# A small extra transfer from rel_bias into a widened index tile, queued among the first loads on the sync engine

A Trainium2 kernel in Tile, reviewed for correctness before it was run.

## The reference

~~~python
import numpy as np
def setup_inputs():
    B, H, S = (2, 8, 2112)
    max_rel = 16
    return {'logits': np.random.randn(B, H, S, S).astype(np.float32), 'rel_bias': np.random.randn(H, 2 * max_rel + 1).astype(np.float32)}
def reference(logits, rel_bias):
    B, H, S, _ = logits.shape
    max_rel = 16
    pos = np.arange(S)
    rel = pos[:, None] - pos[None, :]
    rel_clipped = np.clip(rel, -max_rel, max_rel) + max_rel
    bias = rel_bias[:, rel_clipped].copy()
    logits = logits + bias[None, :, :, :]
    logits = logits - logits.max(axis=-1, keepdims=True)
    exp = np.exp(logits)
    return (exp / exp.sum(axis=-1, keepdims=True)).astype(np.float32)
import numpy as _np_drawn
_drawn = setup_inputs
def setup_inputs():
    _np_drawn.random.seed(92544728)
    return _drawn()
~~~

## The kernel before

This version passed the check below.

~~~python
from contextlib import ExitStack
import concourse.bass as bass
import concourse.tile as tile
from concourse import bass_utils, mybir
from concourse._compat import with_exitstack
FP32 = mybir.dt.float32
I32 = mybir.dt.int32
ACTF = mybir.ActivationFunctionType
ALU = mybir.AluOpType
ENG = mybir.EngineType
@with_exitstack
def kernel_body(
    ctx: ExitStack,
    tc: tile.TileContext,
    logits: bass.AP,
    rel_bias: bass.AP,
    out: bass.AP,
):
    nc = tc.nc
    P = 128
    B, H, S, S2 = logits.shape
    assert S == S2
    MR = 16
    W = 2 * MR + 1
    RP = H * S // P
    NB = S // RP
    assert NB * RP == S and RP * P == H * S and P // NB == H
    FW = S + RP - 1
    BIG = 3.0e38
    NBUF = 4
    R = 6
    M = NBUF // B
    G = M * R
    K = RP // G
    assert K * G == RP
    SW = S + G - 1
    DV = 4
    io = ctx.enter_context(tc.tile_pool(name="io", bufs=1))
    X = [io.tile([P, R * S], FP32, tag=f"X{b}", name=f"X{b}") for b in range(NBUF)]
    F2 = io.tile([P, SW + 1], FP32, tag="F2", name="F2")
    pid = io.tile([P, 2], I32, tag="pid", name="pid")
    own = io.tile([P, W + 2 * NB + 1], FP32, tag="own", name="own")
    rbK, rest, reg = own[:, 0:W], own[:, W : W + NB], own[:, W + NB : W + 2 * NB + 1]
    nmax = io.tile([P, NBUF * R], FP32, tag="nmax", name="nmax")
    tot = io.tile([P, NBUF * R], FP32, tag="tot", name="tot")
    rec = io.tile([P, NBUF * R], FP32, tag="rec", name="rec")
    num = rec[:, 0 : NB + 1]
    ps = ctx.enter_context(tc.tile_pool(name="ps", bufs=1, space=bass.MemoryType.PSUM))
    F = ps.tile([P, 2560], FP32, tag="F", name="F")
    Z = ps.tile([P, 512], FP32, tag="Z", name="Z")
    zc = [0]
    def small(n):
        zc[0] += 16 * -(-n // 16)
        return Z[:, zc[0] - 16 * -(-n // 16) : zc[0] - 16 * -(-n // 16) + n]
    eq, lt = (small(NB) for _ in range(2))
    hsel = small(H)
    le, gt = (small(NB + 1) for _ in range(2))
    qh = small(2)
    def view(t, offset, dims):
        return bass.AP(tensor=t.tensor, offset=t.offset + offset, ap=[[list(t.ap[0])[0], P]] + dims)
    def rows(t, k, m):
        return bass.AP(
            tensor=t.tensor, offset=t.offset + (m // M) * (H * S * S) + (m % M) * R * S + k * (G * S), ap=[[RP * S, P], [1, R * S]],
        )
    with tc.tile_critical(no_gpsimd_drain=True):
        ld = [nc.alloc_semaphore(f"ld{b}") for b in range(NBUF)]
        st = [nc.alloc_semaphore(f"st{b}") for b in range(NBUF)]
        added = nc.alloc_semaphore("added")
        expd = nc.alloc_semaphore("expd")
        scaled = nc.alloc_semaphore("scaled")
        inv = nc.alloc_semaphore("inv")
        inv2 = nc.alloc_semaphore("inv2")
        rb = nc.alloc_semaphore("rb")
        zero = nc.alloc_semaphore("zero")
        idx = nc.alloc_semaphore("idx")
        dve = nc.alloc_semaphore("dve")
        def take(eng, sem, n):
            eng.wait_ge(sem, n).then_inc(sem, -n)
        def load(k, m):
            nc.sync.dma_start(out=X[m][:, :], in_=rows(logits, k, m)).then_inc(ld[m], 16)
        def store(k, m):
            take(nc.scalar, scaled, R)
            nc.scalar.dma_start(out=rows(out, k, m), in_=X[m][:, :]).then_inc(st[m], 16)
        for m in range(NBUF):
            load(0, m)
        with nc.Fori(0, K - 1, 1, engines=[ENG.SP]) as k:
            for m in range(NBUF):
                take(nc.sync, st[m], 16)
                load(k + 1, m)
        for m in range(NBUF):
            take(nc.sync, st[m], 16)
        v = nc.vector
        done = [0]
        def then(ins):
            done[0] += 1
            ins.then_inc(dve, 1)
        def settle():
            take(v, dve, done[0])
            done[0] = 0
        Q = 32
        step = list(F2.ap[0])[0]
        T = F2[:, 0 : H * W]
        v.memset(T, 0.0).then_inc(zero, 1)
        nc.scalar.wait_ge(zero, 1)
        nc.scalar.dma_start(
            out=bass.AP(tensor=F2.tensor, offset=F2.offset, ap=[[Q * step, P // Q], [1, H * W]]),
            in_=bass.AP(tensor=rel_bias.tensor, offset=rel_bias.offset, ap=[[0, P // Q], [1, H * W]]),
        ).then_inc(rb, 16)
        nc.gpsimd.iota(pid[:, :], pattern=[[0, 2]], base=0, channel_multiplier=1).then_inc(idx, 1)
        nc.gpsimd.iota(
            num, pattern=[[1, NB + 1]], base=0, channel_multiplier=0,
            allow_small_or_imprecise_dtypes=True,
        ).then_inc(idx, 1)
        v.wait_ge(idx, 2)
        then(v.tensor_scalar(out=pid[:, 0:1], in0=pid[:, 0:1], scalar1=NB - 1, scalar2=None, op0=ALU.bitwise_and))
        then(v.tensor_scalar(out=pid[:, 1:2], in0=pid[:, 1:2], scalar1=4, scalar2=H - 1,
                             op0=ALU.logical_shift_right, op1=ALU.bitwise_and))
        settle()
        then(v.tensor_copy(out=qh, in_=pid[:, :]))
        settle()
        q, h = qh[:, 0:1], qh[:, 1:2]
        for o, n, s, op in ((eq, NB, q, ALU.is_equal), (lt, NB, q, ALU.is_lt), (hsel, H, h, ALU.is_equal),
                            (le, NB + 1, q, ALU.is_le), (gt, NB + 1, q, ALU.is_gt)):
            then(v.tensor_scalar(out=o, in0=num[:, 0:n], scalar1=s, scalar2=None, op0=op))
        v.wait_ge(rb, 16)
        then(v.stream_shuffle(out=T, in_=T, mask=[0] * Q))
        settle()
        heads = view(F2, H * W, [[W, H], [1, W]])
        then(v.tensor_tensor(out=heads, in0=view(F2, 0, [[W, H], [1, W]]), in1=view(hsel, 0, [[1, H], [0, W]]),
                             op=ALU.mult))
        settle()
        then(v.tensor_reduce(out=rbK, in_=view(F2, H * W, [[1, W], [W, H]]), axis=mybir.AxisListType.X, op=ALU.add))
        settle()
        low, high = rbK[:, W - 1 : W], rbK[:, 0:1]
        C0 = RP - 1 - MR
        bands = view(F, C0, [[RP, NB], [1, W]])
        then(v.tensor_scalar(out=rest, in0=lt, scalar1=low, scalar2=None, op0=ALU.mult))
        then(v.tensor_scalar(out=reg, in0=le, scalar1=low, scalar2=None, op0=ALU.mult))
        settle()
        then(v.scalar_tensor_tensor(out=rest, in0=gt[:, 0:NB], scalar=high, in1=rest, op0=ALU.mult, op1=ALU.add))
        then(v.scalar_tensor_tensor(out=reg, in0=gt, scalar=high, in1=reg, op0=ALU.mult, op1=ALU.add))
        then(v.tensor_tensor(out=bands, in0=view(eq, 0, [[1, NB], [0, W]]), in1=view(rbK, W - 1, [[0, NB], [-1, W]]),
                             op=ALU.mult))
        settle()
        then(v.tensor_tensor(out=bands, in0=bands, in1=view(rest, 0, [[1, NB], [0, W]]), op=ALU.add))
        then(v.tensor_copy(out=view(F, C0 + W, [[RP, NB - 1], [1, RP - W]]),
                           in_=view(reg, 1, [[1, NB - 1], [0, RP - W]])))
        then(v.tensor_copy(out=F[:, 0:C0], in_=reg[:, 0:1].to_broadcast([P, C0])))
        last = C0 + W + (NB - 1) * RP
        then(v.tensor_copy(out=F[:, last:FW], in_=reg[:, NB : NB + 1].to_broadcast([P, FW - last])))
        settle()
        def window(k):
            then(v.tensor_copy(out=F2[:, 0:SW], in_=F[:, bass.ds(RP - G - k * G, SW)]))
            settle()
        def row(m, i):
            return X[m][:, i * S : (i + 1) * S]
        def col(t, m, i, n=1):
            c = m * R + i
            return t[:, c : c + n]
        def add(m):
            take(v, ld[m], 16)
            for i in range(R):
                x = G - 1 - (m % M) * R - i
                v.tensor_tensor_reduce(
                    out=row(m, i), in0=row(m, i), in1=F2[:, x : x + S],
                    scale=-1.0, scalar=BIG, op0=ALU.add, op1=ALU.min, accum_out=col(nmax, m, i),
                ).then_inc(added, 1)
        def exps(m):
            for i in range(R):
                if i < R - 1:
                    nc.scalar.wait_ge(added, i + 1)
                else:
                    take(nc.scalar, added, R)
                nc.scalar.activation(
                    out=row(m, i), in_=row(m, i), func=ACTF.Exp, scale=-1.0, bias=col(nmax, m, i),
                    accum_out=col(tot, m, i),
                ).then_inc(expd, 1)
        def scale_one(m, i):
            v.tensor_scalar_mul(out=row(m, i), in0=row(m, i), scalar1=col(rec, m, i)).then_inc(scaled, 1)
        def scale(m):
            v.wait_ge(expd, DV)
            v.reciprocal(out=col(rec, m, 0, DV), in_=col(tot, m, 0, DV)).then_inc(inv, 1)
            take(v, inv, 1)
            for i in range(DV // 2):
                scale_one(m, i)
            take(v, expd, R)
            v.reciprocal(out=col(rec, m, DV, R - DV), in_=col(tot, m, DV, R - DV)).then_inc(inv2, 1)
            for i in range(DV // 2, DV):
                scale_one(m, i)
        def scale_rest(m):
            take(nc.scalar, inv2, 1)
            for i in range(DV, R):
                nc.scalar.activation(
                    out=row(m, i), in_=row(m, i), func=ACTF.Copy, scale=col(rec, m, i),
                ).then_inc(scaled, 1)
        with nc.Fori(0, K, 1, engines=[ENG.DVE]) as k:
            window(k)
            for m in range(NBUF):
                add(m)
                scale(m)
        with nc.Fori(0, K, 1, engines=[ENG.Activation]) as k:
            for m in range(NBUF):
                exps(m)
                scale_rest(m)
                store(k, m)
_INS = ['logits', 'rel_bias']
_OUTS = [((2, 8, 2112, 2112), 'float32')]
def kernel(**inputs):
    import numpy as _np
    import concourse.bacc as _bacc
    import concourse.tile as _tile
    from concourse import mybir as _mybir
    from concourse.bass_utils import run_bass_kernel_spmd as _run
    nc = _bacc.Bacc("TRN2", target_bir_lowering=False, num_devices=1)
    arrays, args = {}, []
    for name in _INS:
        a = _np.ascontiguousarray(inputs[name])
        if a.dtype.kind in "iu":
            a = a.astype(_np.int64)
        arrays[f"in_{name}_dram"] = a
        args.append(nc.dram_tensor(f"in_{name}_dram", a.shape, _mybir.dt.from_np(a.dtype), kind="ExternalInput").ap())
    for i, (shape, dtype) in enumerate(_OUTS):
        dt = _mybir.dt.from_np(_np.dtype(dtype))
        args.append(nc.dram_tensor(f"out_{i}_dram", shape, dt, kind="ExternalOutput").ap())
    with _tile.TileContext(nc) as tc:
        kernel_body(tc, *args)
    r = _run(nc, [arrays], core_ids=[0])
    got = tuple(r.results[0][f"out_{i}_dram"] for i in range(len(_OUTS)))
    return got[0]
~~~

## The change

The change widens `pid` from two to three int32 columns and uses the new column as the landing place of a tiny transfer of eight words from `rel_bias`. The transfer is queued on SP between the third and fourth initial block loads and has its own semaphore, `tk`. The index set-up on GpSimd and VectorE is narrowed to the first two columns, so the bias band, the softmax loops and the stores are meant to work as before. The aim is to alter the opening DMA sequence without changing the result.

~~~diff
--- before.py
+++ after.py
@@ -37,9 +37,9 @@
     DV = 4
     io = ctx.enter_context(tc.tile_pool(name="io", bufs=1))
     X = [io.tile([P, R * S], FP32, tag=f"X{b}", name=f"X{b}") for b in range(NBUF)]
     F2 = io.tile([P, SW + 1], FP32, tag="F2", name="F2")
-    pid = io.tile([P, 2], I32, tag="pid", name="pid")
+    pid = io.tile([P, 3], I32, tag="pid", name="pid")
     own = io.tile([P, W + 2 * NB + 1], FP32, tag="own", name="own")
     rbK, rest, reg = own[:, 0:W], own[:, W : W + NB], own[:, W + NB : W + 2 * NB + 1]
     nmax = io.tile([P, NBUF * R], FP32, tag="nmax", name="nmax")
     tot = io.tile([P, NBUF * R], FP32, tag="tot", name="tot")
@@ -72,8 +72,9 @@
         inv2 = nc.alloc_semaphore("inv2")
         rb = nc.alloc_semaphore("rb")
         zero = nc.alloc_semaphore("zero")
         idx = nc.alloc_semaphore("idx")
+        tk = nc.alloc_semaphore("tk")
         dve = nc.alloc_semaphore("dve")
         def take(eng, sem, n):
             eng.wait_ge(sem, n).then_inc(sem, -n)
         def load(k, m):
@@ -81,8 +82,12 @@
         def store(k, m):
             take(nc.scalar, scaled, R)
             nc.scalar.dma_start(out=rows(out, k, m), in_=X[m][:, :]).then_inc(st[m], 16)
         for m in range(NBUF):
+            if m == 3:
+                nc.sync.dma_start(out=pid[0:8, 2:3], in_=bass.AP(
+                    tensor=rel_bias.tensor, offset=rel_bias.offset, ap=[[1, 8], [1, 1]],
+                ).bitcast(I32)).then_inc(tk, 16)
             load(0, m)
         with nc.Fori(0, K - 1, 1, engines=[ENG.SP]) as k:
             for m in range(NBUF):
                 take(nc.sync, st[m], 16)
@@ -105,9 +110,9 @@
         nc.scalar.dma_start(
             out=bass.AP(tensor=F2.tensor, offset=F2.offset, ap=[[Q * step, P // Q], [1, H * W]]),
             in_=bass.AP(tensor=rel_bias.tensor, offset=rel_bias.offset, ap=[[0, P // Q], [1, H * W]]),
         ).then_inc(rb, 16)
-        nc.gpsimd.iota(pid[:, :], pattern=[[0, 2]], base=0, channel_multiplier=1).then_inc(idx, 1)
+        nc.gpsimd.iota(pid[:, 0:2], pattern=[[0, 2]], base=0, channel_multiplier=1).then_inc(idx, 1)
         nc.gpsimd.iota(
             num, pattern=[[1, NB + 1]], base=0, channel_multiplier=0,
             allow_small_or_imprecise_dtypes=True,
         ).then_inc(idx, 1)
@@ -115,9 +120,9 @@
         then(v.tensor_scalar(out=pid[:, 0:1], in0=pid[:, 0:1], scalar1=NB - 1, scalar2=None, op0=ALU.bitwise_and))
         then(v.tensor_scalar(out=pid[:, 1:2], in0=pid[:, 1:2], scalar1=4, scalar2=H - 1,
                              op0=ALU.logical_shift_right, op1=ALU.bitwise_and))
         settle()
-        then(v.tensor_copy(out=qh, in_=pid[:, :]))
+        then(v.tensor_copy(out=qh, in_=pid[:, 0:2]))
         settle()
         q, h = qh[:, 0:1], qh[:, 1:2]
         for o, n, s, op in ((eq, NB, q, ALU.is_equal), (lt, NB, q, ALU.is_lt), (hsel, H, h, ALU.is_equal),
                             (le, NB + 1, q, ALU.is_le), (gt, NB + 1, q, ALU.is_gt)):
~~~

## The check

The check is the build for the chip, then a run in the instruction-level simulator with its race detector on. The run must end, and the outputs must be finite and agree with the reference within bounds. The ways it can end:

A. it passes
B. a data race: two accesses to the same memory (SBUF, PSUM or DRAM) that nothing orders, a PSUM bank conflict among them
C. a semaphore race: a wait that different increments can meet, or an increment or clear that is not ordered with a wait and can change what the wait sees
D. deadlock or hang: instructions wait on each other for ever, whether the build finds the cycle, the simulator stops, or the run times out
E. NaN or inf turns up in an output or on the way
F. wrong values: finite, but they differ from the reference by more than the check allows
G. a read of memory that was never written or still holds another tile's data, or an access out of bounds
H. the build refuses the kernel: no space, an operand or instruction that the hardware rules do not allow, or a check of the builder such as low-precision accumulation
I. the chip stops the program with an error

## The review, before the run

**Least trusted place: the new DMA and `tk`.** `nc.sync.dma_start(out=pid[0:8, 2:3], ...).then_inc(tk, 16)` is issued once, before `load(0, 3)`. Nothing waits on `tk`, and nothing reads `pid[:, 2]`. Two questions follow: does the write conflict with another access, and does an unobserved increment conflict with a wait or clear?

**Memory conflict on `pid`.**
- The tile is now 12 bytes per partition. The DMA writes bytes 8–11 on partitions 0–7.
- The GpSimd iota is now `pid[:, 0:2]`, bytes 0–7.
- The two VectorE ops touch `pid[:, 0:1]` and `pid[:, 1:2]`, bytes 0–3 and 4–7.
- The copy into `qh` reads `pid[:, 0:2]`.
- No access still uses `pid[:, :]`, which would have overlapped the unordered DMA and read unwritten bytes on partitions 8–127.
- Neighbouring columns used at once by different engines already pass. VectorE writes `col(nmax, m, i+1)` while ScalarE reads `col(nmax, m, i)`, and there, in SBUF, column separation is enough for the detector.

**Semaphore `tk`.** It receives one increment of 16, with no wait and no clear in the kernel. No wait can be met by the wrong increment. A nonzero final value is not new: `rb` ends at 16, `zero` at 1 and `idx` at 2. The difference is that some engine observed those three. If the tail cleared kernel-allocated semaphores, `tk` would be the one with an unordered increment. No such clear appears in this code. About 20 semaphores are allocated.

**Other semaphores.**
- `ld[m]` gets one load per trip: one prologue load plus K-1 = 10 from the SP loop. That matches 11 takes on VectorE.
- `st[m]` gets 11 stores, taken 10 times in the loop and once after it.
- `added`, `expd` and `scaled` each get R = 6 increments per block and are taken at 6.
- The new transfer shares none of these, and SP issues it without blocking, so no cycle arises. `load(0, 3)` is only queued slightly later.

**Build rules.**
- The source is viewed as int32 by `.bitcast(I32)`, so both sides have one dtype. The Trainium skill's DMA page reserves casting transfers for GpSimd; this one does not cast, so SP may issue it.
- The source pattern `[[1, 8], [1, 1]]` and the destination `[8, 1]` have equal shapes. The last dimension has step 1. Partitions come from dim 0 only, and addresses are 4-byte aligned.
- The source reads words 0–7 of 8 × 33 = 264, so it is in bounds.
- An increment of 16 is a permitted one.

**Space.**
- X takes 4 × 6 × 2112 × 4 = 202752 bytes per partition. F2 takes 2124 × 4 = 8496, padded to 8512.
- `own` takes 288 padded, and `nmax`, `tot` and `rec` take 96 each.
- `pid` goes from 8 to 12 bytes and stays in one 32-byte unit.
- The total is about 211872 bytes, below about 208 KiB. PSUM is untouched.

**Uninitialised reads.** `pid[8:128, 2]` is never written and never read. The first two columns are fully written by the iota, and `v.wait_ge(idx, 2)` precedes their first use.

**Slot reuse.** Every pool has `bufs=1` and every tag is distinct, so no later tile takes `pid`'s bytes while the small transfer may be in flight.

**Values.** `qh` still receives the two columns through `pid[:, 0:2]`, now with a row stride of three words. `q`, `h`, the masks, the bands and F are therefore unchanged. The softmax code is unchanged. The eight words are raw bits in an int32 column that never enters arithmetic, so they cannot produce NaN.

The dead transfer is odd, but it is isolated in bytes, semaphore and dataflow. The remaining doubt is a builder or detector rule about a DMA that nobody waits for.

Chances: A 84%, B 3%, C 5%, D 1%, E 0.5%, F 1%, G 1%, H 4%, I 0.5%.

Forecast: A

## The result

The version failed with a semaphore race.

~~~text
SemaphoreRace: The program ends on core 0 but no engine of the core is ordered after these semaphore increments. Wait for each on core 0 before the program ends (a plain Pool drain also waits for Pool's own DMAs):
  semaphore $116 tk: SP (I-78) (incremented it to 16)
~~~

## The repair

A later version passed the same check. Against the failing version:

~~~diff
--- before.py
+++ after.py
@@ -22,23 +22,24 @@
     assert S == S2
     MR = 16
     W = 2 * MR + 1
-    RP = H * S // P
+    RP = B * H * S // P
     NB = S // RP
-    assert NB * RP == S and RP * P == H * S and P // NB == H
+    assert NB * RP == S and NB & (NB - 1) == 0 and P // NB == B * H
     FW = S + RP - 1
     BIG = 3.0e38
-    NBUF = 4
-    R = 6
-    M = NBUF // B
-    G = M * R
+    NBUF = 3
+    R = 7
+    G = NBUF * R
     K = RP // G
-    assert K * G == RP
+    TAIL = (6, 4, 2)
+    TG = sum(TAIL)
+    assert K * G + TG == RP and len(TAIL) == NBUF
     SW = S + G - 1
-    DV = 4
+    ACT_ROWS = 2
     io = ctx.enter_context(tc.tile_pool(name="io", bufs=1))
     X = [io.tile([P, R * S], FP32, tag=f"X{b}", name=f"X{b}") for b in range(NBUF)]
     F2 = io.tile([P, SW + 1], FP32, tag="F2", name="F2")
-    pid = io.tile([P, 3], I32, tag="pid", name="pid")
+    pid = io.tile([P, 2], I32, tag="pid", name="pid")
     own = io.tile([P, W + 2 * NB + 1], FP32, tag="own", name="own")
     rbK, rest, reg = own[:, 0:W], own[:, W : W + NB], own[:, W + NB : W + 2 * NB + 1]
     nmax = io.tile([P, NBUF * R], FP32, tag="nmax", name="nmax")
@@ -58,10 +59,8 @@
     qh = small(2)
     def view(t, offset, dims):
         return bass.AP(tensor=t.tensor, offset=t.offset + offset, ap=[[list(t.ap[0])[0], P]] + dims)
-    def rows(t, k, m):
-        return bass.AP(
-            tensor=t.tensor, offset=t.offset + (m // M) * (H * S * S) + (m % M) * R * S + k * (G * S), ap=[[RP * S, P], [1, R * S]],
-        )
+    def rows(t, first, n):
+        return bass.AP(tensor=t.tensor, offset=t.offset + first * S, ap=[[RP * S, P], [1, n * S]])
     with tc.tile_critical(no_gpsimd_drain=True):
         ld = [nc.alloc_semaphore(f"ld{b}") for b in range(NBUF)]
         st = [nc.alloc_semaphore(f"st{b}") for b in range(NBUF)]
@@ -73,25 +72,25 @@
         rb = nc.alloc_semaphore("rb")
         zero = nc.alloc_semaphore("zero")
         idx = nc.alloc_semaphore("idx")
-        tk = nc.alloc_semaphore("tk")
         dve = nc.alloc_semaphore("dve")
         def take(eng, sem, n):
             eng.wait_ge(sem, n).then_inc(sem, -n)
-        def load(k, m):
-            nc.sync.dma_start(out=X[m][:, :], in_=rows(logits, k, m)).then_inc(ld[m], 16)
-        def store(k, m):
-            take(nc.scalar, scaled, R)
-            nc.scalar.dma_start(out=rows(out, k, m), in_=X[m][:, :]).then_inc(st[m], 16)
-        for m in range(NBUF):
-            if m == 3:
-                nc.sync.dma_start(out=pid[0:8, 2:3], in_=bass.AP(
-                    tensor=rel_bias.tensor, offset=rel_bias.offset, ap=[[1, 8], [1, 1]],
-                ).bitcast(I32)).then_inc(tk, 16)
-            load(0, m)
+        def load(first, m, n):
+            nc.sync.dma_start(out=X[m][:, 0 : n * S], in_=rows(logits, first, n)).then_inc(ld[m], 16)
+        def store(first, m, n):
+            take(nc.scalar, scaled, n)
+            nc.scalar.dma_start(out=rows(out, first, n), in_=X[m][:, 0 : n * S]).then_inc(st[m], 16)
+        def tail(m):
+            return K * G + sum(TAIL[:m]), m, TAIL[m]
+        for m in range(NBUF):
+            load(m * R, m, R)
         with nc.Fori(0, K - 1, 1, engines=[ENG.SP]) as k:
             for m in range(NBUF):
                 take(nc.sync, st[m], 16)
-                load(k + 1, m)
+                load((k + 1) * G + m * R, m, R)
+        for m in range(NBUF):
+            take(nc.sync, st[m], 16)
+            load(*tail(m))
         for m in range(NBUF):
             take(nc.sync, st[m], 16)
         v = nc.vector
@@ -111,17 +110,17 @@
             out=bass.AP(tensor=F2.tensor, offset=F2.offset, ap=[[Q * step, P // Q], [1, H * W]]),
             in_=bass.AP(tensor=rel_bias.tensor, offset=rel_bias.offset, ap=[[0, P // Q], [1, H * W]]),
         ).then_inc(rb, 16)
-        nc.gpsimd.iota(pid[:, 0:2], pattern=[[0, 2]], base=0, channel_multiplier=1).then_inc(idx, 1)
+        nc.gpsimd.iota(pid[:, :], pattern=[[0, 2]], base=0, channel_multiplier=1).then_inc(idx, 1)
         nc.gpsimd.iota(
             num, pattern=[[1, NB + 1]], base=0, channel_multiplier=0,
             allow_small_or_imprecise_dtypes=True,
         ).then_inc(idx, 1)
         v.wait_ge(idx, 2)
         then(v.tensor_scalar(out=pid[:, 0:1], in0=pid[:, 0:1], scalar1=NB - 1, scalar2=None, op0=ALU.bitwise_and))
-        then(v.tensor_scalar(out=pid[:, 1:2], in0=pid[:, 1:2], scalar1=4, scalar2=H - 1,
+        then(v.tensor_scalar(out=pid[:, 1:2], in0=pid[:, 1:2], scalar1=NB.bit_length() - 1, scalar2=H - 1,
                              op0=ALU.logical_shift_right, op1=ALU.bitwise_and))
         settle()
-        then(v.tensor_copy(out=qh, in_=pid[:, 0:2]))
+        then(v.tensor_copy(out=qh, in_=pid[:, :]))
         settle()
         q, h = qh[:, 0:1], qh[:, 1:2]
         for o, n, s, op in ((eq, NB, q, ALU.is_equal), (lt, NB, q, ALU.is_lt), (hsel, H, h, ALU.is_equal),
@@ -154,60 +153,72 @@
         last = C0 + W + (NB - 1) * RP
         then(v.tensor_copy(out=F[:, last:FW], in_=reg[:, NB : NB + 1].to_broadcast([P, FW - last])))
         settle()
-        def window(k):
-            then(v.tensor_copy(out=F2[:, 0:SW], in_=F[:, bass.ds(RP - G - k * G, SW)]))
+        def window(first, n):
+            then(v.tensor_copy(out=F2[:, 0 : S + n - 1], in_=F[:, bass.ds(RP - n - first, S + n - 1)]))
             settle()
         def row(m, i):
             return X[m][:, i * S : (i + 1) * S]
         def col(t, m, i, n=1):
             c = m * R + i
             return t[:, c : c + n]
-        def add(m):
+        def add(m, n, x):
             take(v, ld[m], 16)
-            for i in range(R):
-                x = G - 1 - (m % M) * R - i
+            for i in range(n):
                 v.tensor_tensor_reduce(
-                    out=row(m, i), in0=row(m, i), in1=F2[:, x : x + S],
+                    out=row(m, i), in0=row(m, i), in1=F2[:, x - i : x - i + S],
                     scale=-1.0, scalar=BIG, op0=ALU.add, op1=ALU.min, accum_out=col(nmax, m, i),
                 ).then_inc(added, 1)
-        def exps(m):
-            for i in range(R):
-                if i < R - 1:
+        def exps(m, n):
+            for i in range(n):
+                if i < n - 1:
                     nc.scalar.wait_ge(added, i + 1)
                 else:
-                    take(nc.scalar, added, R)
+                    take(nc.scalar, added, n)
                 nc.scalar.activation(
                     out=row(m, i), in_=row(m, i), func=ACTF.Exp, scale=-1.0, bias=col(nmax, m, i),
                     accum_out=col(tot, m, i),
                 ).then_inc(expd, 1)
+        def share(n):
+            return max(1, n - ACT_ROWS)
         def scale_one(m, i):
             v.tensor_scalar_mul(out=row(m, i), in0=row(m, i), scalar1=col(rec, m, i)).then_inc(scaled, 1)
-        def scale(m):
-            v.wait_ge(expd, DV)
-            v.reciprocal(out=col(rec, m, 0, DV), in_=col(tot, m, 0, DV)).then_inc(inv, 1)
+        def scale(m, n):
+            d = share(n)
+            v.wait_ge(expd, d)
+            v.reciprocal(out=col(rec, m, 0, d), in_=col(tot, m, 0, d)).then_inc(inv, 1)
             take(v, inv, 1)
-            for i in range(DV // 2):
+            for i in range(d // 2):
                 scale_one(m, i)
-            take(v, expd, R)
-            v.reciprocal(out=col(rec, m, DV, R - DV), in_=col(tot, m, DV, R - DV)).then_inc(inv2, 1)
-            for i in range(DV // 2, DV):
+            take(v, expd, n)
+            v.reciprocal(out=col(rec, m, d, n - d), in_=col(tot, m, d, n - d)).then_inc(inv2, 1)
+            for i in range(d // 2, d):
                 scale_one(m, i)
-        def scale_rest(m):
+        def scale_rest(m, n):
             take(nc.scalar, inv2, 1)
-            for i in range(DV, R):
+            for i in range(share(n), n):
                 nc.scalar.activation(
                     out=row(m, i), in_=row(m, i), func=ACTF.Copy, scale=col(rec, m, i),
                 ).then_inc(scaled, 1)
         with nc.Fori(0, K, 1, engines=[ENG.DVE]) as k:
-            window(k)
+            window(k * G, G)
             for m in range(NBUF):
-                add(m)
-                scale(m)
+                add(m, R, G - 1 - m * R)
+                scale(m, R)
+        window(K * G, TG)
+        for m in range(NBUF):
+            first, _, n = tail(m)
+            add(m, n, RP - 1 - first)
+            scale(m, n)
         with nc.Fori(0, K, 1, engines=[ENG.Activation]) as k:
             for m in range(NBUF):
-                exps(m)
-                scale_rest(m)
-                store(k, m)
+                exps(m, R)
+                scale_rest(m, R)
+                store(k * G + m * R, m, R)
+        for m in range(NBUF):
+            first, _, n = tail(m)
+            exps(m, n)
+            scale_rest(m, n)
+            store(first, m, n)
 _INS = ['logits', 'rel_bias']
 _OUTS = [((2, 8, 2112, 2112), 'float32')]
 def kernel(**inputs):
~~~

## Which parts matter

Each of these was run through the same check:

- only the part of the repair at lines 114 to 124 (from `nc.gpsimd.iota(pid[:, 0:2], pattern=[[0, 2]], base=0, channel_multipli`) of the failing version: was refused by the build ("AssertionError: tensor_copy free size mismatch: AP[0] has 2 elements per partition, AP[1] has 3 elements per partition /   line 231, in kernel: kernel_body(tc, *args) /   line 124, in kernel_body: then(v.tensor_copy(out=qh, in_=pid[:, :]))")
- the repair without its part at lines 114 to 124 (from `nc.gpsimd.iota(pid[:, 0:2], pattern=[[0, 2]], base=0, channel_multipli`) of the failing version: gave wrong values ("output 0 (2, 8, 2112, 2112): relative error 7.716e-01 (under 2e-2 is asked for); farthest at (0, 3, 130, 123): 0.0032328320667147636 for 0.24640317261219025")

## Why

**The fault.** Two added statements make it. `tk = nc.alloc_semaphore("tk")` creates a semaphore. The transfer into `pid[0:8, 2:3]` ends in `.then_inc(tk, 16)`. No `wait_ge` or `take` on `tk` exists on any engine.

**How the message arises.** The Python branch `if m == 3` is true once, so SP issues the transfer once, between `load(0, 2)` and `load(0, 3)`. Its completion raises `tk` to 16, which is the value in the message: `semaphore $116 tk: SP (I-78) (incremented it to 16)`. At program end the detector asks whether any engine is ordered after such a transfer's increment. For `tk` none is.

**Why the other transfers do not cover it.**
- Each of them is observed. `ld[m]` is taken by VectorE in `add`. `st[m]` is taken by SP, 10 times per buffer in the loop and once in the closing `take(nc.sync, st[m], 16)`. `rb` is met by `v.wait_ge(rb, 16)`.
- A wait on a later load from SP does not help: VectorE takes `ld[3]` in `add`, and the detector still reports `tk`. The Trainium skill's page "DMA: Bandwidth & Descriptors" says that completion is not in order per issuing engine, and names the DMA's own completion semaphore as the ordering a kernel has.
- The message offers a plain Pool drain only for Pool's own DMAs. This one was issued from SP. The block also carries `no_gpsimd_drain=True`.

The final value of 16 is not the complaint. `rb` also ends at 16 in the passing kernel. What `tk` lacks is an engine ordered after its increment.

**What removes it.** The repair deletes the allocation of `tk` and the four-line `if m == 3` transfer inside the prologue loop. This is a cure and not a way round the check: no unobserved transfer remains, and no instruction ever read `pid[:, 2]`, so no data is lost. The kernel before the change, which has neither line, passed the same check.

**What has nothing to do with it.**
- The return of `pid` to `[P, 2]`, and of `pid[:, 0:2]` to `pid[:, :]`, is clean-up. The slices cannot go back to `pid[:, :]` while `pid` keeps three columns. Lines 114 to 124 alone were refused by the build, because `pid[:, :]` then has 3 elements per partition and `qh` has 2.
- The rest is a new layout: the batch folded into the partitions, `NBUF = 3`, `R = 7` and the `TAIL` blocks. None of it concerns `tk`.
- Within lines 114 to 124, only the shift amount can matter to the new layout. There `RP` is 2·8·2112/128 = 264 and `NB` is 8, so the head is `(p >> 3) & 7`. With the old shift of 4, partition 24, which holds rows 0 to 263 of head 3 of batch 0, picks head 1. The repair without that part failed at (0, 3, 130, 123), which lies on that partition. That is a layout fault of its own, and that run's report names no semaphore race.

**Smallest repairs.** Reverting the change gives the earlier kernel, which passed. If the transfer is to stay, one `nc.sync.wait_ge(tk, 16)` beside the closing takes of `st[m]` is what the message asks for (not run).

**Not settled.** Deleting only `tk` and its transfer, with the three-column `pid` kept, was not run. Neither was the failing version with the wait added, so whether its outputs are right is not shown.

## On a chip

Nothing shown ran on a chip. By the code, harm within this kernel is unlikely: the eight words are sent early and their bytes are never read. The real exposure would be a write or increment landing after the program ended; the Trainium skill's DMA page lets only the full count of 16 prove that data has landed, and here no engine looks for it.

## The review in hindsight

The review found the fact that fails and set it aside. It wrote that `tk` gets "one increment of 16, with no wait and no clear in the kernel", and then "The difference is that some engine observed those three."

From the first it concluded "No wait can be met by the wrong increment." That is true, but stopping there assumes a semaphore fault needs a wait to go wrong. It did not check whether an increment that no engine is ordered after is itself an offence at program end. It then looked for a clear of `tk`: "No such clear appears in this code."

The code hinted at the rule. After the SP loop, `for m in range(NBUF): take(nc.sync, st[m], 16)` is followed by no load, so its waits collect the last stores before the end. Listing every `then_inc` beside its wait leaves `tk` as the single entry without one. Letter C was given 5%, and the closing doubt about "a DMA that nobody waits for" was put to a builder or detector rule without being followed up.

The checks on bytes, space, dtypes and the other counts are contradicted by nothing in the runs.

## What to carry to other kernels

When a change adds a transfer under manual semaphores, list every semaphore that is incremented and name the engine that waits for its full count before the program ends. A transfer whose data nobody reads should still get that wait, or be deleted. Do not count on a wait on a later DMA from the same engine as a substitute, because completion need not follow issue order.
